# A change to a kernel

A Trainium2 kernel in raw Bass. Each change is traced through the code before it is run; then its result is given, and at the end why.

## The inputs

From the reference program:

~~~python
D_MODEL = 1024
BATCH = 1
SEQ = 512
DEPTH = 1
DEC_BATCH = 8
DEC_SEQ = 4
PAST_LEN = 4096
PAGE_SIZE = 128
MIX_WIDTH = 2 * D_MODEL
SSD_WIDTH = MIX_WIDTH // 2
SSD_HEAD_DIM = 64
SSD_HEADS = SSD_WIDTH // SSD_HEAD_DIM
SSD_GROUPS = 2
SSD_STATE = 64
SSD_CHUNK = 128
SSD_CONV_DIM = SSD_WIDTH + 2 * SSD_GROUPS * SSD_STATE
LRU_WIDTH = MIX_WIDTH - SSD_WIDTH
LRU_BLOCKS = 16
LRU_BLOCK_DIM = LRU_WIDTH // LRU_BLOCKS
LRU_C = 8.0
CONV_W = 4
IN_PROJ_DIM = SSD_WIDTH + SSD_CONV_DIM + SSD_HEADS + 2 * LRU_WIDTH
PEER_HEADS = 8
PEER_KEYS = 128
PEER_EXPERTS = PEER_KEYS * PEER_KEYS
PEER_TOPK = 16
PEER_QDIM = 256
PEER_HALF = PEER_QDIM // 2
PEER_BLOCK = 256
PLE_DIM = 256
EPS = 1e-6
kernel_name = 'hymba_ssd_rglru_peer_step'
~~~

The reference program's inputs, by name, type and shape:

~~~text
x_prompt: float32 [1, 512, 1024]
x_sample: float32 [8, 4, 1024]
state_ssd: float32 [1, 8, 16, 64, 64]
state_ssd_conv: float32 [1, 8, 3, 1280]
state_lru: float32 [1, 8, 1024]
state_lru_conv: float32 [1, 8, 3, 1024]
p_prompt: float32 [1, 1, 512, 256]
p_sample: float32 [1, 8, 4, 256]
norm_mix: float32 [1, 1024]
w_in: float32 [1, 1024, 4368]
conv_ssd_w: float32 [1, 4, 1280]
conv_ssd_b: float32 [1, 1280]
dt_bias: float32 [1, 16]
a_log: float32 [1, 16]
d_skip: float32 [1, 16]
norm_ssd: float32 [1, 1024]
conv_lru_w: float32 [1, 4, 1024]
conv_lru_b: float32 [1, 1024]
w_rgate: float32 [1, 16, 64, 64]
b_rgate: float32 [1, 1024]
w_igate: float32 [1, 16, 64, 64]
b_igate: float32 [1, 1024]
lru_lambda: float32 [1, 1024]
norm_lru: float32 [1, 1024]
w_out: float32 [1, 2048, 1024]
norm_ffn: float32 [1, 1024]
peer_wq: float32 [1, 1024, 2048]
peer_keys: float32 [1, 8, 2, 128, 128]
peer_u: float32 [1, 16384, 1024]
peer_v: float32 [1, 16384, 1024]
norm_ple_gate: float32 [1, 1024]
w_ple_gate: float32 [1, 1024, 1024]
w_ple_proj: float32 [1, 256, 1024]
norm_ple_out: float32 [1, 1024]
norm_final: float32 [1024]
~~~

## The kernel

This version passes the check below. Parts that the changes do not touch are left out, as marked.

~~~python
import concourse.bass as bass
from concourse import mybir
from contextlib import ExitStack
F32 = mybir.dt.float32
F32R = mybir.dt.float32r
BF16 = mybir.dt.bfloat16
U32 = mybir.dt.uint32
ALU = mybir.AluOpType
ACT = mybir.ActivationFunctionType
AX = mybir.AxisListType
ds = bass.ds
P = 128
D = 1024
ND = D // P
NP = 512
NB, LB = 8, 4
T = NP + NB * LB
HT = T // 2
CW = 4
NH, HD, NS, NG = 16, 64, 64, 2
HG = NH // NG
# ... lines 22 to 28 left out
PH, PK, TK = 8, 128, 16
NDB = NC
DT = NP - P
NIT = 2 * PH + PK
# ... lines 33 to 35 left out
UITEM = [m for m in range(NIT) if m not in QITEM]
GTK = 32
NGB = DT // GTK
NU = DT // 4
# ... lines 40 to 42 left out
XL0, GA0, ZZ0, XB0, OL0, OS0 = 1, 9, 17, 25, 35, 43
NW = OS0 + ND
# ... lines 45 to 68 left out
class Shared:
    def __init__(self, nc, ctx):
        self.nc, self.ctx, self.named = nc, ctx, {}
        base = (nc.sbuf_base + 63) // 64 * 64
        (self.h, self.ident, self.ones, self.par, self.epsc), self.free = plan(
            nc, base, ("h", [P, ND, T], F32), ("ident", [P, P], F32), ("ones", [P, P], F32),
            ("par", [P, NCOL], F32), ("epsc", [P, 1], F32))
        self.free = (self.free + 63) // 64 * 64
        self.PS = ctx.enter_context(nc.psum_tensor("PS", [P, 8, 512], F32))
# ... lines 78 to 81 left out
    def pair(self, s, m=P):
        return self.PS[0:m, 2 * s:2 * s + 2, 0:HT]
# ... lines 84 to 86 left out
    def norm_act(self, a, r, src, sq, rstd, ready=None, more=0):
        S = self.sem
        for k in range(ND):
            if r * ND + k >= 2:
                a.wait_ge(S("sq_free"), r * ND + k - 1)
            if ready:
                a.wait_ge(S(ready), more + k + 1)
            a.activation(sq[:, k % 2, :], src[:, k, :], ACT.Square).then_inc(S("sq_ready"), 1)
        a.wait_ge(S("sq_free"), (r + 1) * ND)
        if r >= 1:
            a.wait_ge(S("normed"), r * ND)
        a.activation(halves(rstd[:, :]), self.pair(3), ACT.Sqrt, scale=1.0 / D, bias=self.epsc[:, 0:1]
                     ).then_inc(S("root"), 1)
    def norm_pe(self, pe, r, sq):
        S = self.sem
        for k in range(ND):
            pe.wait_ge(S("sq_ready"), r * ND + k + 1)
            for q in range(2):
                m = pe.matmul(self.pair(3)[:, q, :], self.ones[:, :], sq[:, k % 2, q * HT:(q + 1) * HT],
                              start=(k == 0), stop=(k == ND - 1))
            m.then_inc(S("sq_free"), 1)
    def norm_dve(self, v, r, src, dst, g, rstd):
        S = self.sem
# ... lines 110 to 115 left out
class Ring:
    def __init__(self, nc, sh, uw, vn, start):
        self.S, self.uw, self.vn = sh.sem, uw, vn
        (self.Rw, self.Rh, self.Rl), self.end = plan(
            nc, start, ("Rw", [P, 4, D], F32), ("Rh", [P, 4, D], F32R), ("Rl", [P, 4, D], F32R))
    def load(self, sp, m):
        q = m % 4
        if m >= 4:
            sp.wait_ge(self.S("rhi"), m - 3)
            sp.wait_ge(self.S("rlo"), m - 3)
        src = self.uw[m, :, :, :].rearrange("p k j -> p (k j)") if m < NIT else self.vn[(m - NIT) * P:(m - NIT + 1) * P, :]
        sp.dma_start(self.Rw[:, q, :], src).then_inc(self.S("rw%d" % q), 16)
    def hi(self, a, m):
        q = m % 4
        a.wait_ge(self.S("rw%d" % q), 16 * (m // 4 + 1))
        if m >= 4:
            a.wait_ge(self.S("wmm"), m - 3)
        a.copy(self.Rh[:, q, :], self.Rw[:, q, :]).then_inc(self.S("rhi"), 1)
    def lo(self, v, m):
        q = m % 4
        v.wait_ge(self.S("rhi"), m + 1)
        v.tensor_tensor(self.Rl[:, q, :], self.Rw[:, q, :], self.Rh[:, q, :].bitcast(F32), ALU.subtract
                        ).then_inc(self.S("rlo"), 1)
def mixer(nc, sh, ring, x, wm, par, head, w_rg, w_ig, conv_in, s0, lru0, ssd_p, ssd_s, conv_o, lru_o):
    S, PS, pair, col = sh.sem, sh.PS, sh.pair, sh.col
    h, ident, ones, epsc, par_sb = sh.h, sh.ident, sh.ones, sh.epsc, sh.par
    SL = ND * T * 4
    def at(name, offset, shape, dt=F32):
        return nc.alloc_sbuf_tensor_at(name, shape, dt, offset=offset)
    def after(offset, size):
        return offset + (size + 63) // 64 * 64
    (xl, gg, sq, cin, cout, mask, mask2, TM, nacm, lv, lo_), A2 = plan(
        nc, sh.free, ("xl", [P, ND, T], F32), ("gg", [P, ND, T], F32), ("sq", [P, 2, T], F32),
        ("cin", [P, NXC, NB, CW - 1], F32), ("cout", [P, NXC, 27], F32), ("mask", [P, P], F32),
        ("mask2", [2 * 32, 32], F32), ("TM", [P, 3, NC, NH], F32), ("nacm", [P, NC, NH], F32),
        ("lv", [P, 7, ND], F32), ("lo", [P, ND, 1 + NB], F32))
    assert A2 <= sh.free + RING_AT
    A2 = sh.free + RING_AT
    AT = A2 + 2 * SL
    A3 = AT + 2 * SL
    (Wr, Whi, Wlo), A4 = plan(nc, A3, ("Wr", [P, 2, ND, P], F32), ("Whi", [P, 2, ND, P], F32R),
                              ("Wlo", [P, 2, ND, P], F32R))
    A5 = A4 + SL
    A6 = A5 + NXS * T * 4
    A7 = after(A6, 4 * PADT * 4)
    (Btok, rstd, AZ, l0, lt, spl, hv, segm, smS, eS, selJ, gmask, dec), end = plan(
        nc, A7, ("Btok", [P, NC, P], F32), ("rstd", [P, T], F32), ("AZ", [NH, 3, 2, 32], F32),
        ("l0", [P, ND, NB], F32), ("lt", [P, 4, NB], F32), ("spl", [P, 2, ND], F32), ("hv", [NH, 4], F32),
        ("segm", [64, NB], F32), ("smS", [64, 3, HG], F32), ("eS", [64, HG], F32), ("selJ", [NH, HG], F32),
        ("gmask", [NH, NG], F32), ("dec", [P, NC, HG], F32))
    xn = at("xn", A2 + SL, [P, ND, T])
    xhi = at("xhi", A2, [P, ND, T], F32R)
    xlo = at("xlo", A2 + SL, [P, ND, T], F32R)
    ylh = at("ylh", sh.free, [P, ND, T], F32R)
    yll = at("yll", sh.free + SL, [P, ND, T], F32R)
    ig = at("ig", AT, [P, ND, T])
    av = at("av", AT + SL, [P, 4, T])
    th = at("th", AT + SL + SL // 2, [P, 4, T])
    rg = at("rg", A5, [P, ND, T])
    dtw = at("dtw", A5, [NH, 6, T])
    smask = at("smask", A5 + 6 * T * 4, [NH, T])
    wr = at("wr", A4, [P, ND, P])
    wi = at("wi", A4 + 4096, [P, ND, P])
    dts, acs, eacs, wts = [at(nm, A4 + 8192 + q * T * 4, [NH, T]) for q, nm in
                           enumerate(("dts", "acs", "eacs", "wts"))]
    sz = at("sz", A4, [P, ND, T])
    xs = at("xs", A5, [P, NXS, T])
    xpad = at("xpad", A6, [P, 2, PADT])
    ctmp = at("ctmp", A6 + (2 * PADT * 4 + 31) // 32 * 32, [P, 2, PADT])
    (XZ, CZ, BZ, Ls, xdS, yoS, t1, CBs, CBm), _ = plan(
        nc, AT, ("XZ", [P, ND, 64], F32), ("CZ", [P, NB * 64 + 64], F32), ("BZ", [P, 64], F32),
        ("Ls", [64, HG, 32], F32), ("xdS", [64, HG * HD], F32), ("yoS", [64, HG * HD], F32),
        ("t1", [P, ND, 32], F32), ("CBs", [64, 32], F32), ("CBm", [P, NC, NG, P], F32))
    LA = AT + 14976
    assert _ <= LA, _ - AT
    L = [at("L0", LA, [P, NH, P]), at("L1", LA + 8192, [P, NH, P]),
         at("L2", A2, [P, NH, P]), at("L3", A2 + 8192, [P, NH, P])]
    s0s = at("s0s", LA, [P, HG, NB, HD])
    (xwS, ces), _ = plan(nc, LA + 16384, ("xwS", [64, HG * HD], F32), ("ces", [P, HG, 32], F32))
    assert _ <= A3, _ - A3
    (xdt, xw, ST, stt, BTb), _ = plan(
        nc, A2 + 16384, ("xdt", [P, NH * HD], F32), ("xw", [P, NH * HD], F32), ("ST", [P, 2, HG * HD], F32),
        ("stt", [P, HG * HD], F32), ("BTb", [64, NB, P], F32))
    assert _ <= AT
    sq8 = at("sq8", A2, [P, ND, T])
    sq8l = at("sq8l", AT + SL, [P, ND, T])
    ce = at("ce", A6, [P, 2, HG, P])
# ... lines 203 to 208 stand in the diff
    eacd = nc.dram_tensor("eacd", [NC, NH, P], F32, kind="Internal").ap()
    acss = nc.dram_tensor("acss", [NH, 32], F32, kind="Internal").ap()
    eacss = nc.dram_tensor("eacss", [NH, 32], F32, kind="Internal").ap()
    def conv_of(n):
        return n - XL0 if XL0 <= n < GA0 else n - XB0 + ND if XB0 <= n < OL0 else None
    def chan(i):
        return NXS + i if i < ND else XBT[i - ND]
    def chunk(c):
        return slice(c * P, (c + 1) * P)
    def sync(sp):
        def load(n):
            if n >= 2:
                sp.wait_ge(S("wlo"), n - 1)
# ... lines 222 to 236 left out
        for n in range(2, NW):
            load(n)
            if n == 4:
                sp.wait_ge(S("const"), 28)
                for w_sb, w_in in ((wr, w_rg), (wi, w_ig)):
                    for q in range(2):
                        sp.dma_start(w_sb[q * 64:q * 64 + 64, :, q * 64:q * 64 + 64],
# ... lines 244 to 263 left out
            if n == 38:
# ... lines 265 to 267 left out
                sp.wait_ge(S("mm"), OL0)
# ... lines 269 to 281 left out
        sp.wait_ge(S("mm"), OS0 + 5)
# ... lines 283 to 287 left out
    def pool(g):
        k = S("const")
        g.memset(ones[:, :], 1.0).then_inc(k, 1)
# ... lines 291 to 315 left out
        for q in range(2):
            r = slice(q * 32, q * 32 + 32)
# ... lines 318 to 324 left out
        for q in range(2):
            r = slice(q * 32, q * 32 + 32)
# ... lines 327 to 360 left out
    def tensor(pe):
        def pair_free(n):
# ... lines 363 to 365 left out
            elif i is not None:
                pe.wait_ge(S("evac"), 3 * (i + 1))
            elif n < ZZ0:
                pe.wait_ge(S("gze"), n - GA0 + 1)
            elif n < XB0:
                pe.wait_ge(S("gze"), n - GA0 + 1)
            elif n < OS0:
                pe.wait_ge(S("ole"), n - OL0 + 1)
            else:
# ... lines 375 to 388 stand in the diff
                    pe.wait_ge(S("sll"), ND + k + 1)
# ... lines 390 to 398 stand in the diff
            if m >= 1:
                pe.wait_ge(S("sig"), 2 * m)
            for w_sb, b in ((wr, 2), (wi, 3)):
                for q in range(2):
                    r = pe.matmul(pair(b)[:, q, :], w_sb[:, m, :], xl[:, m, q * HT:(q + 1) * HT],
                                  start=True, stop=True)
            r.then_inc(S("rg_mm"), 1)
        def token_scalars():
            pe.wait_ge(S("sig"), 2 * ND)
            pe.wait_ge(S("spv"), 33)
            pe.wait_ge(S("const"), 28)
            for q, src in enumerate((acs, dts, wts)):
                for c in range(NC):
                    pe.transpose(PS[:, 4, (q * NC + c) * NH:(q * NC + c + 1) * NH], src[:, chunk(c)],
                                 ident[0:NH, 0:NH])
# ... lines 414 to 416 left out
        def sums(r, k, src):
            pe.wait_ge(S("sq_ready"), r * ND + k + 1)
            for q in range(2):
                m = pe.matmul(pair(3)[:, q, :], ones[:, :], src[:, q * HT:(q + 1) * HT],
                              start=(k == 0), stop=(k == ND - 1))
            m.then_inc(S("sq_free"), 1)
# ... lines 423 to 428 left out
        def cb():
            pe.wait_ge(S("act_c"), 2 * (ND + 2))
            pe.wait_ge(S("tmv"), 5)
            for c in range(NC):
                for g in range(NG):
                    r = slice(g * 64, g * 64 + 64)
# ... lines 435 to 461 left out
        def outputs(c):
# ... lines 463 to 470 left out
            for hd in range(NH):
# ... lines 472 to 475 left out
                if c >= 1:
                    r = slice(g * 64, g * 64 + 64)
# ... lines 478 to 488 left out
        def sample_outputs():
# ... lines 490 to 492 left out
            for hd in range(NH):
                g, j = hd // HG, hd % HG
                q = hd % 2
                r = slice(g * 32, g * 32 + 32)
# ... lines 497 to 504 left out
        def sample_turn():
            pe.wait_ge(S("sad"), 1)
            for jj in range(4):
                m = pe.transpose(PS[:, 7, jj * 64:(jj + 1) * 64], yoS[:, jj * P:(jj + 1) * P], ident[0:64, 0:64])
            m.then_inc(S("ymm"), 1)
        def sample_state(b):
            pe.wait_ge(S("xdw"), 4 * NC + 2)
            pe.wait_ge(S("cbm"), 4)
            pe.wait_ge(S("sad"), 5)
            if b >= 2:
# ... lines 515 to 522 stand in the diff
            if n == ZZ0 + 1:
                token_scalars()
            if n == 26:
                for k in range(ND):
                    sums(1, k, sq8l[:, k, :])
            if n == 28:
                b_tokens()
            if n == 30:
                cb()
            if n == 32:
# ... lines 533 to 547 left out
            if OS0 <= n < OS0 + 4:
                sample_state(2 * (n - OS0))
                sample_state(2 * (n - OS0) + 1)
            if n == OS0:
# ... lines 552 to 557 left out
        for q in range(2):
            m = pe.matmul(pair(3)[:, q, :], ones[:, :], sqa[:, q * HT:(q + 1) * HT], start=True, stop=False)
        pe.wait_ge(S("sq_ready"), 4 * ND)
        for q in range(2):
            m = pe.matmul(pair(3)[:, q, :], ones[:, :], sq[:, (ND - 1) % 2, q * HT:(q + 1) * HT], start=False,
                          stop=True)
        m.then_inc(S("sq_free"), ND)
    def scalar(a):
        def hi(n):
            s = n % 2
            a.wait_ge(S("wf%d" % s), 16 * (n // 2 + 1))
            if n >= 2:
                a.wait_ge(S("mm"), n - 1)
            a.copy(Whi[:, s, :, :], Wr[:, s, :, :]).then_inc(S("whi"), 1)
        def conv_in_(i, n):
            s = i % 2
            a.wait_ge(S("mm"), n + 1)
# ... lines 575 to 580 left out
            a.copy(xpad[:, s, CW - 1:CW - 1 + HT], pr[:, 0, 0:HT]).then_inc(S("evac"), 1)
            a.copy(xpad[:, s, CW - 1 + HT:PADP], pr[:, 1, 0:NP - HT]).then_inc(S("evac"), 1)
            a.copy(xpad[:, s, PADP:PADT].rearrange("p (b t) -> p b t", b=NB)[:, :, CW - 1:],
                   pr[:, 1, NP - HT:HT].rearrange("p (b t) -> p b t", b=NB)).then_inc(S("evac"), 1)
# ... lines 585 to 590 left out
        def conv_out(i):
            s = i % 2
            func, dst = (ACT.Copy, xl[:, i, :]) if i < ND else (ACT.Silu, xs[:, chan(i), :])
# ... lines 594 to 601 left out
        def sigmoids(m):
            a.wait_ge(S("rg_mm"), m + 1)
            a.activation(halves(rg[:, m, :]), pair(2), ACT.Sigmoid, bias=col("b_r", m)).then_inc(S("sig"), 1)
            a.activation(halves(ig[:, m, :]), pair(3), ACT.Sigmoid, bias=col("b_i", m)).then_inc(S("sig"), 1)
# ... lines 606 to 619 left out
        def square(r, k, dst, src):
            a.activation(dst, src, ACT.Square).then_inc(S("sq_ready"), 1)
        def norm_root(r, dst):
            a.wait_ge(S("sq_free"), (r + 1) * ND)
            a.activation(halves(dst), pair(3), ACT.Sqrt, scale=1.0 / D, bias=epsc[:, 0:1]).then_inc(S("root"), 1)
        def exps(c):
            a.wait_ge(S("lmin"), c + 1)
            for hd in range(NH):
                m = a.activation(L[c][:, hd, :], L[c][:, hd, :], ACT.Exp, bias=nacm[:, c, hd:hd + 1])
            m.then_inc(S("lexp"), 1)
        a.preload_act_table(ACT.Sqrt)
        a.wait_ge(S("const"), 2)
# ... lines 632 to 638 stand in the diff
        norm_root(0, rstd[:, :])
        for k in range(ND):
            a.wait_ge(S("normed"), k + 1)
            a.copy(xhi[:, k, :], xn[:, k, :]).then_inc(S("xhi"), 1)
        for n in range(1, NW + 1):
            p = n - 1
            i = conv_of(p)
            if i is not None:
                if i not in (0, ND):
# ... lines 648 to 651 left out
            if GA0 <= p < ZZ0:
                a.wait_ge(S("mm"), p + 1)
                a.copy(halves(gg[:, p - GA0, :]), pair(p % 2)).then_inc(S("gze"), 1)
            if ZZ0 <= p < XB0:
                a.wait_ge(S("mm"), p + 1)
# ... lines 657 to 659 left out
                a.copy(halves(sz[:, p - ZZ0, :]), pair(p % 2)).then_inc(S("gze"), 1)
            if 2 <= n + 1 < NW:
# ... lines 662 to 702 left out
            if n == 19:
# ... lines 704 to 708 left out
                a.copy(TM[:, :, :, :], PS[:, 4, 0:3 * NC * NH].rearrange("p (q c h) -> p q c h", q=3, c=NC)
                       ).then_inc(S("tmv"), 1)
                a.copy(smS[:, :, :], PS[0:64, 5, 0:3 * HG].rearrange("p (q j) -> p q j", q=3)).then_inc(S("tmv"), 1)
                a.mul(nacm[:, :, :], PS[:, 4, 0:NC * NH].rearrange("p (c h) -> p c h", c=NC), -1.0
# ... lines 713 to 761 left out
            if n == 42:
# ... lines 763 to 765 left out
                a.activation(sq8[:, :, NP:T], xs[:, 0:ND, NP:T], ACT.Square).then_inc(S("sq_ready"), ND)
# ... lines 767 to 769 left out
            if n == NW - 1:
                for m in range(3):
                    ring.hi(a, m)
            if n >= OS0 + 2:
                d = n - OS0 - 2
# ... lines 775 to 777 left out
                square(3, d, sq[:, d % 2, :], h[:, d, :])
        a.wait_ge(S("ose"), 2 * ND)
        a.wait_ge(S("sqa"), ND - 3)
        square(3, ND - 1, sq[:, (ND - 1) % 2, :], h[:, ND - 1, :])
        ring.hi(a, 3)
    def vector(v):
        w = S("spv")
        def lo(n):
            s = n % 2
            v.wait_ge(S("whi"), n + 1)
            v.tensor_tensor(Wlo[:, s, :, :], Wr[:, s, :, :], Whi[:, s, :, :].bitcast(F32), ALU.subtract
                            ).then_inc(S("wlo"), 1)
        def conv(i):
            s = i % 2
            v.wait_ge(S("cv0"), i + 1)
            for k in range(1, CW):
                if k > 1:
                    v.wait_ge(S("cv"), 3 * i + k - 1)
                v.scalar_tensor_tensor(out=ctmp[:, s, 0:NCV], in0=xpad[:, s, k:k + NCV],
                                       scalar=col("conv_w", k * NXC + chan(i)), in1=ctmp[:, s, 0:NCV],
                                       op0=ALU.mult, op1=ALU.add).then_inc(S("cv"), 1)
        def xlo_(k):
            v.wait_ge(S("xhi"), k + 1)
            v.tensor_tensor(xlo[:, k, :], xn[:, k, :], xhi[:, k, :].bitcast(F32), ALU.subtract).then_inc(S("xlo"), 1)
        def gate_x(m):
            v.wait_ge(S("sig"), 2 * (m + 1))
            v.tensor_tensor(ig[:, m, :], ig[:, m, :], xl[:, m, :], ALU.mult).then_inc(S("igx"), 1)
        def one_minus(m):
# ... lines 806 to 810 left out
            v.scalar_tensor_tensor(out=th[:, q, :], in0=rg[:, m, :], scalar=1.0, in1=th[:, q, :], op0=ALU.add,
                                   op1=ALU.mult).then_inc(S("l1ma"), 1)
        def scan_in(m0):
# ... lines 814 to 821 left out
            v.tensor_tensor(ig[:, m0:m0 + 4, NP:T:LB], ig[:, m0:m0 + 4, NP:T:LB], lt[:, :, :], ALU.add
                            ).then_inc(u, 1)
            v.memset(av[:, :, NP:T:LB], 0.0).then_inc(u, 1)
        def scan(m):
            v.wait_ge(S("lsi"), m // 4 * 7 + 7)
            v.tensor_tensor_scan(out=rg[:, m, :], data0=av[:, m % 4, :], data1=ig[:, m, :], initial=0.0,
                                 op0=ALU.mult, op1=ALU.add).then_inc(S("scan"), 1)
# ... lines 829 to 843 left out
        def l_min(c):
            v.wait_ge(S("ab%d" % (c // 2)), 32)
            v.wait_ge(S("tmv"), 3)
            v.tensor_tensor(L[c][:, :, :], L[c][:, :, :],
                            TM[:, 0, c, :].unsqueeze(2).broadcast_to([P, NH, P]), ALU.min).then_inc(S("lmin"), 1)
# ... lines 849 to 862 left out
        def state_add(c):
# ... lines 864 to 868 left out
            else:
# ... lines 870 to 876 left out
                v.tensor_tensor(st(c), s3, new, ALU.add).then_inc(S("stu"), 1)
# ... lines 878 to 883 left out
        def y_add(c):
            v.wait_ge(S("ymm"), c + 1)
            v.wait_ge(S("szs"), 2)
            for b in range(2):
                for t in range(4 * b, 4 * b + 4):
                    m = v.scalar_tensor_tensor(out=xs[:, t, chunk(c)], in0=xs[:, t, chunk(c)], scalar=col("d_skip", t),
                                               in1=PS[:, 4 + b, (t % 4) * P:(t % 4 + 1) * P], op0=ALU.mult, op1=ALU.add)
# ... lines 891 to 895 left out
        def lru_add(d):
            n = OL0 + d
            v.wait_ge(S("mm"), n + 1)
            hs = halves(h[:, d, :])
            v.tensor_tensor(hs, hs, pair(n % 2), ALU.add).then_inc(S("ole"), 1)
        def ssd_add(d):
            n = OS0 + d
            v.wait_ge(S("mm"), n + 1)
# ... lines 904 to 906 left out
            v.tensor_tensor(halves(tmp[:, :]), pair(n % 2), halves(rstdB[:, :]), ALU.mult).then_inc(S("ose"), 1)
            v.wait_ge(S("ose"), 2 * d + 1)
            v.wait_ge(S("ole"), d + 1)
            v.tensor_tensor(h[:, d, :], h[:, d, :], tmp[:, :], ALU.add).then_inc(S("ose"), 1)
# ... lines 911 to 913 left out
        def ssd_lo(k, part):
            t = slice(0, NP) if part == 0 else slice(NP, T)
            if part == 0:
                v.wait_ge(S("shl"), 2 * k + 2)
            else:
                v.wait_ge(S("shl"), 2 * ND + k + 1)
                v.wait_ge(S("sq_ready"), 3 * ND)
            v.scalar_tensor_tensor(out=yl[:, k, t], in0=xs[:, k, t], scalar=col("norm_ssd", k),
                                   in1=yh[:, k, t].bitcast(F32), op0=ALU.mult, op1=ALU.subtract).then_inc(S("sll"), 1)
        def square_add(d):
            v.wait_ge(S("sq_ready"), 3 * ND + d + 1)
            if d >= 2:
                v.wait_ge(S("sqa"), d - 1)
            v.tensor_tensor(sqa[:, :], sq[:, 0, :] if d == 1 else sqa[:, :], sq[:, d % 2, :], ALU.add
                            ).then_inc(S("sqa"), 1)
        def sample_add(b):
# ... lines 930 to 935 stand in the diff
        recip(0, rstd[:, :])
        v.wait_ge(S("rst"), 1)
        for k in range(ND):
            v.scalar_tensor_tensor(out=xn[:, k, :], in0=h[:, k, :], scalar=col("norm_mix", k), in1=rstd[:, :],
                                   op0=ALU.mult, op1=ALU.mult).then_inc(S("normed"), 1)
            if k >= 1:
                xlo_(k - 1)
        xlo_(ND - 1)
        for n in range(1, NW + 1):
# ... lines 945 to 961 left out
            if OL0 <= p < OS0:
                lru_add(p - OL0)
            if 2 <= n + 1 < NW:
                lo(n + 1)
            if n == 1:
                v.wait_ge(S("small_in"), 48)
                v.wait_ge(S("mm"), 1)
                v.tensor_scalar(halves(dts[:, :]), pair(0, NH), hv[:, 0:1], None, ALU.add).then_inc(S("dt_v"), 1)
            if n == 3:
                bufs = (lambda q: dtw[:, q, :], lambda q: lv[:, q, :])
                v.wait_ge(S("spa"), 5)
                for b in bufs:
                    v.tensor_scalar(b(1), b(0), 1.0, None, ALU.add).then_inc(w, 1)
# ... lines 975 to 988 left out
            if n == 5:
# ... lines 990 to 995 left out
                for b in bufs:
                    v.tensor_tensor(b(5), b(5), b(4), ALU.add).then_inc(w, 1)
# ... lines 998 to 1000 left out
                v.scalar_tensor_tensor(out=dts[:, :], in0=dts[:, :], scalar=0.0, in1=dtw[:, 5, :], op0=ALU.max,
                                       op1=ALU.add).then_inc(w, 1)
                v.tensor_tensor(lv[:, 5, :], lv[:, 5, :], lv[:, 6, :], ALU.add).then_inc(w, 1)
# ... lines 1004 to 1008 left out
                v.tensor_tensor_scan(out=acs[:, :], data0=smask[:, :], data1=dtw[:, 4, :], initial=0.0, op0=ALU.mult,
                                     op1=ALU.add).then_inc(w, 1)
                v.wait_ge(w, 24)
                a3 = acs[:, 0:NP].rearrange("h (c l) -> h c l", c=NC)
                v.tensor_tensor(wts[:, 0:NP].rearrange("h (c l) -> h c l", c=NC),
                                a3[:, :, P - 1:P].broadcast_to([NH, NC, P]), a3, ALU.subtract).then_inc(S("spv"), 1)
                a3 = acs[:, NP:T].rearrange("h (b l) -> h b l", b=NB)
                v.tensor_tensor(wts[:, NP:T].rearrange("h (b l) -> h b l", b=NB),
                                a3[:, :, LB - 1:LB].broadcast_to([NH, NB, LB]), a3, ALU.subtract).then_inc(S("spv"), 1)
# ... lines 1018 to 1052 left out
            if n == 29:
                v.wait_ge(S("zc"), 3)
                v.wait_ge(S("act_c"), 2 * (ND + 2))
                for q in range(NG):
                    r = slice(q * 64, q * 64 + 64)
# ... lines 1058 to 1097 left out
            if n == 41:
# ... lines 1099 to 1107 left out
                v.tensor_tensor(t4, t4, PS[:, 4:6, 0:P].rearrange("p g (j l) -> p g j l", j=4), ALU.add
                                ).then_inc(S("sad"), 1)
            if n == 42:
                v.wait_ge(S("ymm"), NC + 2)
                v.wait_ge(S("sad"), 3)
                v.tensor_tensor(t4, t4, PS[:, 7, 0:256].rearrange("p (j g l) -> p g j l", j=4, g=NG), ALU.add
# ... lines 1114 to 1120 left out
                v.wait_ge(S("ymm"), NC + 1)
                v.wait_ge(S("abs"), 64)
                v.tensor_tensor(s0s[:, :, :, :], s0s[:, :, :, :],
                                ces[:, :, LB - 1:32:LB].unsqueeze(3).broadcast_to([P, HG, NB, HD]), ALU.mult
                                ).then_inc(S("s0d"), 1)
                v.wait_ge(S("s0d"), 1)
            if n == OS0 + 1:
                recip(2, rstdB[:, :])
                v.sem_inc(S("normed"), ND)
            if OS0 < n <= OS0 + 4:
# ... lines 1131 to 1143 stand in the diff
    S, PS, pair, h, ident = sh.sem, sh.PS, sh.pair, sh.h, sh.ident
    def after_mixer(e):
        for name, n in (("mm", NW), ("ose", 2 * ND), ("out_s", 16 * 3), ("sp_out", 16), ("root", 4)):
            e.wait_ge(S(name), n)
    (gd, dots, coef, idxU, xtok, Xh, Xl), R0 = plan(
        nc, sh.free, ("gd", [P, IDC], F32), ("dots", [P, IDC], F32), ("coef", [P, IDC], F32), ("idxU", [P, IDC], U32),
        ("xtok", [P, D], F32), ("Xh", [P, ND, T], F32R), ("Xl", [P, ND, T], F32R))
    assert R0 <= sh.free + RING_AT
    Rh, Rl = ring.Rh, ring.Rl
    (Ab, ug, yacc, yaccS, xtokS, fold), R0 = plan(
        nc, ring.end, ("Ab", [P, 4, DT], F32), ("ug", [P, 4, D], F32), ("yacc", [P, D], F32), ("yaccS", [P, D], F32),
        ("xtokS", [P, D], F32), ("fold", [P, 32], F32))
    sh.yaccS, sh.fold = yaccS, fold
# ... lines 1157 to 1167 left out
    (gs, ijg, iota, iotaX), _ = plan(
        nc, max(R2, e_), ("gs", [P, NDB - 1, 3, P], F32), ("ijg", [P, 3, DT], F32), ("iota", [P, PK], F32),
        ("iotaX", [P, TK, 64], BF16))
    (Aoh, Boh, stg, Asq, ijn), g_ = plan(
        nc, R0, ("Aoh", [P, 4, 4, PK], F32), ("Boh", [P, 2, 8, PK], F32), ("stg", [P, 2, PK, GTK], F32), ("Asq", [P, 2, PK], F32), ("ijn", [P, DT], F32))
    assert g_ <= max(R2, e_)
    (Aq, Gq0, Hh, Hl), _ = plan(
        nc, R0, ("Aq", [P, 3, 4, DT], F32), ("Gq0", [P, NGB, 8 * GTK], F32),
        ("Hh", [P, 2, 4, DT], F32R), ("Hl", [P, 2, 4, DT], F32R))
    Gq = [Gq0, nc.alloc_sbuf_tensor_at("Gq1", [P, NGB, 8 * GTK], F32, offset=sh.free + 4 * 640 + 4 * D + 4 * ND * T)]
    gates = nc.dram_tensor("gates", [NGB, P, PK, GTK], F32, kind="Internal").ap()
    acts = nc.dram_tensor("acts", [PK, P, DT], F32, kind="Internal").ap()
    VI = NIT
    NALL = NIT + PK
# ... lines 1182 to 1189 left out
    def head_at(n, at):
        return HEAD_AT.index(n - at) if n - at in HEAD_AT else None
# ... lines 1192 to 1203 left out
    def sync(sp):
# ... lines 1205 to 1222 left out
        for m in range(4, NALL + 8):
# ... lines 1224 to 1229 left out
            if m == NIT + 70:
                early[0](sp)
            if m == NIT + 6:
                sp.wait_ge(S("wmm"), NIT)
# ... lines 1234 to 1255 left out
        p.memset(yaccS[:, :], 0.0).then_inc(S("cst"), 1)
        p.wait_ge(S("cst"), 4)
        for r in range(2 * IDC):
            if r % 80 == 0 and r < IDC:
                p.wait_ge(S("idx"), r // 80 + 1)
            need(p, "sdt", r - 3)
            p.indirect_dma_start(out=ug[:, r % 4, :], out_offset=None, in_=un if r < IDC else vn,
                                 in_offset=bass.IndirectOffsetOnAxis(ap=idxU[:, r % IDC:r % IDC + 1], axis=0)
                                 ).then_inc(S("gt%d" % (r % 4)), 16)
# ... lines 1265 to 1277 stand in the diff
                    for f in range(2):
                        r = pe.matmul(pair(1)[:, f, :], w_sb[:, q, w], x_sb[:, k, f * HT:(f + 1) * HT],
                                      start=first, stop=last)
            r.then_inc(S("wmm"), 1)
        def u_item(m, g):
            q = m % 4
            pe.wait_ge(S("rlo"), m + 1)
            need(pe, "glu", g - 1)
            out = PS[:, g % 2, 0:DT]
            for k in range(ND):
                w = slice(k * P, (k + 1) * P)
                pe.matmul(out, Rh[:, q, w], Xh[:, k, P:NP], start=(k == 0), stop=False)
                pe.matmul(out, Rh[:, q, w], Xl[:, k, P:NP], start=False, stop=False)
                r = pe.matmul(out, Rl[:, q, w], Xh[:, k, P:NP], start=False, stop=(k == ND - 1))
            r.then_inc(S("wmm"), 1)
        def v_item(m):
            q, g = m % 4, m - VI
            pe.wait_ge(S("rlo"), m + 1)
            pe.wait_ge(S("hlo"), g // 4 + 1)
            hh, hl = Hh[:, (g // 4) % 2, g % 4, :], Hl[:, (g // 4) % 2, g % 4, :]
            for d in range(ND):
                out = PS[:, d, P:NP]
                w = slice(d * P, (d + 1) * P)
                pe.matmul(out, Rh[:, q, w], hh, start=(g == 0), stop=False)
                pe.matmul(out, Rh[:, q, w], hl, start=False, stop=False)
                r = pe.matmul(out, Rl[:, q, w], hh, start=False, stop=(g == PK - 1))
                if g == PK - 1:
                    pe.transpose(PS[:, d, 0:P], yacc[:, w], ident[:, :]).then_inc(S("fin"), 1)
            r.then_inc(S("wmm"), 1)
        def token_rows():
            pe.wait_ge(S("root"), 4)
            pe.wait_ge(S("x4"), 1)
            for k in range(ND):
                m = pe.transpose(PS[:, 4 + k // 4, (k % 4) * P:(k % 4 + 1) * P], xf[:, k, 0:P], ident[:, :])
            m.then_inc(S("xt"), 1)
            for k in range(ND):
                m = pe.transpose(PS[:, 6 + k // 4, (k % 4) * P:(k % 4 + 1) * P], ug[:, 0, k * P:(k + 1) * P],
                                 ident[:, :])
            m.then_inc(S("xt"), 1)
# ... lines 1317 to 1332 left out
                for q in range(3):
                    m = pe.transpose(PS[:, 4 + b, q * P:(q + 1) * P], gs[:, b, q, :], ident[:, :])
                m.then_inc(S("gtp"), 1)
        def gate_unit(j):
            pe.wait_ge(S("ga"), j + 1)
            pe.wait_ge(S("gaa"), 2 * j + 2)
            pe.wait_ge(S("gb"), j // 2 + 1)
            need(pe, "gev", j - 1)
            for u in range(4):
                t = 4 * (j % 2) + u
# ... lines 1343 to 1355 stand in the diff
                turns()
            for j in units(n):
                gate_unit(j)
        pe.wait_ge(S("glu"), PK)
        pe.wait_ge(S("gev"), NU)
        for n in range(NIT, NALL):
            if n == NALL - 1:
                pe.wait_ge(S("sdt"), 2 * IDC)
            v_item(n)
    def scalar(a):
        a.wait_ge(S("sq_free"), 4 * ND)
        a.activation(halves(rstd[:, :]), pair(3), ACT.Sqrt, scale=1.0 / D, bias=sh.epsc[:, 0:1]).then_inc(S("root"), 1)
        a.preload_act_table(ACT.Gelu_apprx_tanh)
        def q_out(n, i):
            a.wait_ge(S("wmm"), n + 1)
            need(a, "scm", i - 1)
            a.copy(halves(qT[:, i % 2, :]), pair(1)).then_inc(S("qev"), 1)
        def u_out(n, g):
            a.wait_ge(S("wmm"), n + 1)
            need(a, "as%d" % (g % 4), 16 * (g // 4))
            a.activation(Ab[:, g % 4, :], PS[:, g % 2, 0:DT], ACT.Gelu_apprx_tanh).then_inc(S("glu"), 1)
        def score_out(hd):
            q, r = hd // 4, slice(32 * (hd % 4), 32 * (hd % 4) + 32)
# ... lines 1379 to 1406 left out
        def h_hi(i):
            a.wait_ge(S("hfd"), i + 1)
            need(a, "wmm", VI + 4 * (i - 1) if i >= 2 else 0)
# ... lines 1410 to 1415 left out
        for k in range(ND):
            a.wait_ge(S("normed"), 3 * ND + k + 1)
            a.copy(Xh[:, k, :], xf[:, k, :]).then_inc(S("xs"), 1)
        a.wait_ge(S("out_s"), 16 * 3)
        for n in range(NIT):
# ... lines 1421 to 1441 left out
            if n == NIT - 1:
                h_hi(0)
        for n in range(NIT, NALL):
            if n + 4 < NALL:
                ring.hi(a, n + 4)
            if n == NIT + 100:
# ... lines 1448 to 1454 left out
    def vector(v):
# ... lines 1456 to 1458 left out
        def x_lo(k):
            v.wait_ge(S("xs"), k + 1)
            v.tensor_tensor(Xl[:, k, :], xf[:, k, :], Xh[:, k, :].bitcast(F32), ALU.subtract).then_inc(S("xl"), 1)
        for k in range(ND):
            v.scalar_tensor_tensor(out=xf[:, k, :], in0=h[:, k, :], scalar=sh.col("norm_ffn", k), in1=rstd[:, :],
# ... lines 1464 to 1473 left out
        def topk(hd, part):
# ... lines 1475 to 1497 left out
            elif part == 3:
                a_, b_ = m16[:, 0:nb, 0, :], m16[:, 0:nb, 1, :]
                v.tensor_tensor(cand[:, 0:nb, 0:16], a_[:, :, 0:1].broadcast_to([P, nb, 16]), b_, ALU.add).then_inc(tc, one())
                v.tensor_tensor(cand[:, 0:nb, 16:72].rearrange("p b (x y) -> p b x y", x=7),
                                    a_[:, :, 1:8].unsqueeze(3).broadcast_to([P, nb, 7, 8]),
                                    b_[:, :, 0:8].unsqueeze(2).broadcast_to([P, nb, 7, 8]), ALU.add).then_inc(tc, one())
                v.tensor_tensor(cand[:, 0:nb, 72:80], a_[:, :, 8:16], b_[:, :, 0:1].broadcast_to([P, nb, 8]),
                                    ALU.add).then_inc(tc, one())
# ... lines 1506 to 1532 left out
        def decode(g):
# ... lines 1534 to 1548 left out
            v.tensor_scalar(tu[:, 3, :], t, -1.0, 0.0, ALU.add, ALU.max).then_inc(tc, one())
            v.wait_ge(tc, ntc[0])
            v.tensor_tensor(ab[:, 0, :], tu[:, 3, :], tu[:, 2, :], ALU.add).then_inc(tc, one())
# ... lines 1552 to 1554 left out
            v.tensor_tensor(ab[:, 1, :], tu[:, 0, :], tu[:, 1, :], ALU.add).then_inc(tc, one())
            v.wait_ge(tc, ntc[0])
        def tree(e, out):
            for m in (8, 4, 2):
                v.tensor_tensor(e[:, :, 0:m, :], e[:, :, 0:m, :], e[:, :, m:2 * m, :], ALU.add).then_inc(tc, one())
                v.wait_ge(tc, ntc[0])
            v.tensor_tensor(out, e[:, :, 0, :], e[:, :, 1, :], ALU.add).then_inc(tc, one())
        def lookup(g, b):
# ... lines 1563 to 1572 left out
            else:
# ... lines 1574 to 1581 left out
                v.scalar_tensor_tensor(out=idxU[:, 80 * g:80 * g + 80], in0=ij0[:, 0, :], scalar=float(PK),
                                           in1=ij0[:, 1, :], op0=ALU.mult, op1=ALU.add).then_inc(tc, one())
        def softmax(g):
            v.wait_ge(S("cf"), g + 1)
            sm = tu[:, 4, :]
            v.tensor_reduce(gm[:, 0, 0:16].rearrange("p (b h) -> p b h", b=NDB),
                                std(sm).rearrange("p b k h -> p b h k"), AX.X, ALU.add).then_inc(tc, one())
            v.tensor_reduce(gm[:, 0, 16:17], sm[:, NDB * 64:], AX.X, ALU.add).then_inc(tc, one())
# ... lines 1590 to 1625 left out
        def row(r):
# ... lines 1627 to 1629 left out
            if r < IDC:
                v.tensor_tensor_reduce(ug[:, q, :], ug[:, q, :], (xtok if own else xtokS)[:, :], 1.0, 0.0, ALU.mult,
                                       ALU.add, dots[:, c:c + 1]).then_inc(S("sdt"), 1)
            else:
                y = yacc if own else yaccS
                v.wait_ge(S("sdt"), r)
                v.scalar_tensor_tensor(out=y[:, :], in0=ug[:, q, :], scalar=coef[:, c:c + 1],
                                       in1=y[:, :], op0=ALU.mult, op1=ALU.add).then_inc(S("sdt"), 1)
        v.wait_ge(S("cst"), 4)
        for n in range(NALL):
# ... lines 1640 to 1659 left out
            if n == 3:
                v.tensor_reduce(fold[:, :], ident[:, :].rearrange("p (q t) -> p t q", q=4), AX.X, ALU.add
# ... lines 1662 to 1671 left out
            if n == NIT + 101:
                early[2](v)
            if n == NIT - 2:
                h_full(0)
            if n == NIT - 1:
# ... lines 1677 to 1687 left out
        for d in range(ND):
            v.wait_ge(S("fin"), d + 1)
            v.tensor_tensor(h[:, d, 0:NP], h[:, d, 0:NP], PS[:, d, :], ALU.add).then_inc(S("add"), 1)
        v.wait_ge(S("fin"), ND + 1)
        v.tensor_tensor(h[:, :, NP:T], h[:, :, NP:T], PS[:, 6, 0:256].rearrange("p (k t) -> p k t", k=ND), ALU.add
                        ).then_inc(S("fo"), ND)
    return sync, pool, tensor, scalar, vector
def closing(nc, sh, pT, w_plg, w_plp, y):
    S, PS, pair, h, ones = sh.sem, sh.PS, sh.pair, sh.h, sh.ones
    NALL = NIT + PK
    def at(name, offset, shape, dt=F32):
        return nc.alloc_sbuf_tensor_at(name, shape, dt, offset=offset)
    F0 = sh.free + 4 * 4 * IDC
    F1 = F0 + 4 * KP * T
    praw, plo = at("ple_raw", F0, [P, KP, T]), at("ple_lo", F0, [P, KP, T], F32R)
    phi = at("ple_hi", F0 + 4 * D + 4 * ND * T + 4 * NGB * 8 * GTK, [P, KP, T], F32R)
    wpr, wpl = at("wp_raw", F1, [P, KP, D]), at("wp_lo", F1, [P, KP, D], F32R)
    wph = at("wp_hi", F1 + 4 * KP * D, [P, KP, D], F32R)
    A0 = sh.free + RING_AT
    B0 = A0 + 3 * 16 * D + 4 * 4 * DT
    C0 = B0 + 16 * D
    D0 = C0 + 3 * 4 * D + 128
    E0 = D0 + 4 * 3 * 4 * DT + 4 * NGB * 8 * GTK + 2 * 4 * 8 * DT
    spots = [E0, B0, B0 + 8 * D] + [A0 + 8 * D * q for q in range(5)]
    Wr = [at("cw_raw%d" % n, o + 4 * D, [P, ND, P]) for n, o in enumerate(spots)]
    Wl = [at("cw_lo%d" % n, o + 4 * D, [P, ND, P], F32R) for n, o in enumerate(spots)]
    Wh = [at("cw_hi%d" % n, o, [P, ND, P], F32R) for n, o in enumerate(spots)]
    assert E0 + 8 * D <= nc.sbuf_usable_end
    (tmp, gbuf, sq, sqa, rstdF), _ = plan(
        nc, A0 + 40 * D, ("c_tmp", [P, 2, HT], F32), ("c_gate", [P, 2, HT], F32), ("c_sq", [P, 4, HT], F32),
        ("c_sqa", [P, 2, HT], F32), ("c_rstdF", [P, 2, HT], F32))
    assert _ <= B0
    (rstdG, rstdO), _ = plan(nc, C0, ("c_rstdG", [P, 2, HT], F32), ("c_rstdO", [P, 2, HT], F32))
    (xhi, xlo, pp), _ = plan(
        nc, D0, ("c_xhi", [P, ND, T], F32R), ("c_xlo", [P, ND, T], F32R), ("c_pp", [P, ND, T], F32))
    assert _ <= E0
    (mv, yb, sq5), _ = plan(
        nc, sh.free, ("c_mv", [P, ND, T], F32), ("c_y", [P, ND, T], F32), ("c_sq5", [P, ND, HT], F32))
    assert _ <= A0
    BANK = [4, 5, 0, 1, 2, 3]
    def half(t, q):
        return t[:, q * HT:(q + 1) * HT]
    def gate_bank(i):
        return PS[:, BANK[i % 6], 0:HT]
    def early_sync(sp):
        sp.wait_ge(S("wmm"), NIT)
# ... lines 1734 to 1738 left out
    def early_scalar(a):
        a.wait_ge(S("wmm"), NIT)
# ... lines 1741 to 1754 left out
    def sync(sp):
# ... lines 1756 to 1758 left out
        sp.wait_ge(S("wmm"), NALL)
# ... lines 1760 to 1769 left out
    def tensor(pe):
        def ple(d):
            pe.wait_ge(S("cwlo"), 2)
            if d < 3:
                pe.wait_ge(S("add"), 2 * d + 2)
            else:
                pe.wait_ge(S("plg"), d - 2)
            w = slice(d * P, (d + 1) * P)
            for k in range(KP):
                for w_sb, x_sb, first, last in ((wph, phi, k == 0, False), (wph, plo, False, False),
                                                (wpl, phi, False, k == KP - 1)):
                    for q in range(2):
                        m = pe.matmul(pair(d % 3)[:, q, :], w_sb[:, k, w], half(x_sb[:, k, :], q),
                                      start=first, stop=last)
            m.then_inc(S("plm"), 1)
        def gate(i):
# ... lines 1786 to 1791 left out
            for k in range(ND):
                if i == 0:
                    pe.wait_ge(S("clo"), k + 1)
                for w_sb, x_sb, first, last in ((Wh[n], xhi, k == 0, False), (Wh[n], xlo, False, False),
                                                (Wl[n], xhi, False, k == ND - 1)):
                    m = pe.matmul(gate_bank(i), w_sb[:, k, :], half(x_sb[:, k, :], q), start=first, stop=last)
            m.then_inc(S("plm"), 1)
        def total(q, src, first, last):
            return pe.matmul(PS[:, 6 + q, 0:HT], ones[:, :], src, start=first, stop=last)
        ple(0)
        pe.wait_ge(S("add"), 7)
        for k in range(ND):
            m = pe.matmul(PS[:, 6, 32 * k:32 * k + 32], sh.yaccS[:, k * P:(k + 1) * P], sh.fold[:, :], start=True,
# ... lines 1805 to 1824 left out
        total(1, sq[:, 3, :], False, True).then_inc(S("cpe"), 1)
# ... lines 1826 to 1831 left out
    def scalar(a):
        def ple_out(d):
            a.wait_ge(S("plm"), d + 1)
            a.copy(halves(pp[:, d, :]), pair(d % 3)).then_inc(S("plg"), 1)
# ... lines 1836 to 1843 left out
        def gated_square(i):
# ... lines 1845 to 1848 left out
            a.activation(sq[:, i % 4, :], half(mv[:, n, :], q), ACT.Square).then_inc(S("csq"), 1)
        def root(buf, src, count):
            a.wait_ge(S("cpe"), count)
            a.activation(buf, src, ACT.Sqrt, scale=1.0 / D, bias=sh.epsc[:, 0:1]).then_inc(S("root"), 1)
# ... lines 1853 to 1858 left out
        a.wait_ge(S("wmm"), NALL)
        for d in range(ND):
            a.activation(xhi[:, d, :], h[:, d, :], ACT.Copy, scale=sh.col("norm_plg", d)).then_inc(S("chi"), 1)
# ... lines 1862 to 1865 left out
        for d in range(ND):
            if d >= 2:
                a.wait_ge(S("csa"), max(1, d - 2))
            a.activation(sq[:, 2 * (d % 2):2 * (d % 2) + 2, :], halves(h[:, d, :]), ACT.Square
# ... lines 1870 to 1873 left out
        root(rstdG[:, :, :], pair(3), 1)
        a.preload_act_table(ACT.Sigmoid)
        for i in range(2 * ND):
# ... lines 1877 to 1881 left out
            if i == 11:
                a.preload_act_table(ACT.Sqrt)
                root(rstdO[:, 0, :], PS[:, 6, 0:HT], 2)
# ... lines 1885 to 1890 left out
        root(rstdO[:, 1, :], PS[:, 7, 0:HT], 3)
        root(rstdF[:, 0, :], PS[:, 6, 0:HT], 3 + ND)
        for k in range(ND):
            res_square(1, k)
        root(rstdF[:, 1, :], PS[:, 7, 0:HT], 3 + 2 * ND)
    def vector(v):
# ... lines 1897 to 1914 left out
        def square_add(i):
            q, n = i // ND, i % ND
            c = ND - 1 + i - q
            v.wait_ge(S("csq"), ND + i + 1)
            if n >= 2:
                v.wait_ge(S("csa"), c - 1)
            v.tensor_tensor(sqa[:, q, :], sq[:, (i - 1) % 4, :] if n == 1 else sqa[:, q, :], sq[:, i % 4, :], ALU.add
                            ).then_inc(S("csa"), 1)
        def residual(q, k):
            v.scalar_tensor_tensor(out=half(mv[:, k, :], q), in0=half(mv[:, k, :], q), scalar=sh.col("norm_plo", k),
                                   in1=rstdO[:, q, :], op0=ALU.mult, op1=ALU.mult).then_inc(S("csc"), 1)
            v.wait_ge(S("csc"), q * ND + k + 1)
            v.tensor_tensor(half(h[:, k, :], q), half(h[:, k, :], q), half(mv[:, k, :], q), ALU.add
                            ).then_inc(S("res"), 1)
        def final(q):
            recip(rstdF[:, q, :], 8 + q)
            for k in range(ND):
                v.scalar_tensor_tensor(out=half(yb[:, k, :], q), in0=half(h[:, k, :], q), scalar=sh.col("norm_fin", k),
                                       in1=rstdF[:, q, :], op0=ALU.mult, op1=ALU.mult).then_inc(S("yd"), 1)
        for d in range(ND):
            v.wait_ge(S("chi"), d + 1)
            v.scalar_tensor_tensor(out=xlo[:, d, :], in0=h[:, d, :], scalar=sh.col("norm_plg", d),
                                   in1=xhi[:, d, :].bitcast(F32), op0=ALU.mult, op1=ALU.subtract).then_inc(S("clo"), 1)
        w_lo(1)
        for d in range(1, ND):
# ... lines 1940 to 1942 left out
            v.tensor_tensor(sqa[:, :, :], sq[:, 0:2, :] if d == 1 else sqa[:, :, :],
                            sq[:, 2 * (d % 2):2 * (d % 2) + 2, :], ALU.add).then_inc(S("csa"), 1)
# ... lines 1945 to 1947 left out
        for i in range(2 * ND):
# ... lines 1949 to 1953 left out
            if i >= 2 and (i - 2) % ND >= 1:
                square_add(i - 2)
# ... lines 1956 to 1961 left out
        square_add(2 * ND - 2)
# ... lines 1963 to 1968 left out
def build(nc, x, wm, par, head, w_rg, w_ig, conv_in, s0, lru0, keys, uw, vn, un, pT, w_plg, w_plp, y, ssd_p, ssd_s, conv_o, lru_o):
    with ExitStack() as ctx:
        sh = Shared(nc, ctx)
        ring = Ring(nc, sh, uw, vn, sh.free + RING_AT)
        early, last = closing(nc, sh, pT, w_plg, w_plp, y)
        stages = (mixer(nc, sh, ring, x, wm, par, head, w_rg, w_ig, conv_in, s0, lru0, ssd_p, ssd_s, conv_o, lru_o),
                  experts(nc, sh, ring, keys, vn, un, early), last)
# ... lines 1976 to 1996 left out
def layout(i):
# ... lines 1998 to 2007 left out
    s3, s4 = s2 + NH, s2 + NH + D
    xbc, w_out = tiles(w[:, s1:s2]), tiles(g["w_out"][0])
    wm = np.zeros((NW, P, ND, P), np.float32)
    wm[0, :, :, 0:NH] = w[:, s2:s3].reshape(ND, P, NH).transpose(1, 0, 2)
    wm[XL0:GA0], wm[GA0:ZZ0], wm[ZZ0:XB0] = tiles(w[:, s4:]), tiles(w[:, s3:s4]), tiles(w[:, :s1])
    wm[XB0:OL0] = xbc[XBT]
    wm[OL0:OS0], wm[OS0:NW] = w_out[:, :, ND:2 * ND], w_out[:, :, 0:ND]
# ... lines 2015 to 2032 left out
    uw = np.empty((NIT, P, ND, P), np.float32)
# ... lines 2034 to 2043 left out
def kernel(**inputs):
# ... lines 2045 to 2054 left out
    ssd_state_p = r["ssd_p"].reshape(NG, NS, HG, HD).transpose(0, 2, 3, 1).reshape(1, 1, NH, HD, NS)
    ssd_state_s = r["ssd_s"].reshape(NG, NS, HG, NB, HD).transpose(3, 0, 2, 4, 1).reshape(1, NB, NH, HD, NS)
# ... lines 2057 to 2064 left out
~~~

## The check

Each version is built for the chip and then run in the instruction-level simulator with its race detector on. The run must end, and the outputs must be finite and agree with the reference within bounds. A version can fail by a data race, a semaphore race, a deadlock, NaN or inf, wrong values, a read of memory that it has not written, or a refusal by the build. The simulator fills memory that was never written with NaN and refuses most reads of bytes that still belong to an earlier tile. The race detector takes semaphore waits and drains, with what follows from them, as order. Queue order serves between TensorE's matmuls and transposes, except in the row-tile case below; on another engine it does not order a compute instruction's write after an earlier compute instruction's read, whatever the distance. It also counts as data races, when nothing orders them, two engines on one PSUM bank and 32-partition quadrant, reads included; two matmuls from different row tiles of one tiling mode into one bank and quadrant; and two Pool instructions in which different Q7 cores both read or both write the same 16 partitions, the cores being counted from each operand's start partition. A wait on an engine's compute instruction covers its earlier compute instructions. Most reads of SBUF or PSUM bytes last written under another tensor's name are refused, padding included.

## Change 1, to the kernel above

~~~diff
--- before.py
+++ after.py
@@ -203,6 +203,7 @@
     tmp = at("tmp", A6, [P, T])
     rstdB = at("rstdB", A6 + 2 * T * 4, [P, T])
     sqa = at("sqa", A6 + T * 4, [P, T])
+    sqz = at("sqz", A4, [P, T])
     yh = at("yh", A4, [P, ND, T], F32R)
     yl = at("yl", A5, [P, ND, T], F32R)
     acsd = nc.dram_tensor("acsd", [NC, NH, P], F32, kind="Internal").ap()
@@ -375,14 +376,11 @@
                 pe.wait_ge(S("ose"), 2 * (n - OS0 + 1))
         def tile(n):
             s = n % 2
-            m = NH if n == 0 else P
             b_hi, b_lo = (xhi, xlo) if n < OL0 else (ylh, yll) if n < OS0 else (yh, yl)
             pe.wait_ge(S("wlo"), n + 1)
             if n >= 2:
                 pair_free(n - 2)
             for k in range(ND):
-                if n == 0:
-                    pe.wait_ge(S("xlo"), k + 1)
                 if n == OL0:
                     pe.wait_ge(S("yll"), k + 1)
                 if n == OS0:
@@ -390,9 +388,22 @@
                 for w_sb, x_sb, first, last in ((Whi, b_hi, k == 0, False), (Whi, b_lo, False, False),
                                                 (Wlo, b_hi, False, k == ND - 1)):
                     for q in range(2):
-                        r = pe.matmul(pair(s, m)[:, q, :], w_sb[:, s, k, 0:m], x_sb[:, k, q * HT:(q + 1) * HT],
+                        r = pe.matmul(pair(s)[:, q, :], w_sb[:, s, k, :], x_sb[:, k, q * HT:(q + 1) * HT],
                                       start=first, stop=last)
             r.then_inc(S("mm"), 1)
+        def first_tiles():
+            pe.wait_ge(S("wlo"), 2)
+            for k in range(ND):
+                pe.wait_ge(S("xlo"), k + 1)
+                for n in range(2):
+                    m = NH if n == 0 else P
+                    for w_sb, x_sb, first, last in ((Whi, xhi, k == 0, False), (Whi, xlo, False, False),
+                                                    (Wlo, xhi, False, k == ND - 1)):
+                        for q in range(2):
+                            r = pe.matmul(pair(n, m)[:, q, :], w_sb[:, n, k, 0:m], x_sb[:, k, q * HT:(q + 1) * HT],
+                                          start=first, stop=last)
+                    if k == ND - 1:
+                        r.then_inc(S("mm"), 1)
         def lru_gate(m):
             pe.wait_ge(S("act_c"), 2 * (m + 1))
             pe.wait_ge(S("lw_in"), 64)
@@ -515,8 +526,12 @@
                 pe.wait_ge(S("s0d"), b)
             pe.matmul(PS[:, 4 + b % 2, :], BTb[:, b, :], xwS[:, :], start=True, stop=True).then_inc(S("stm"), 1)
         pe.wait_ge(S("const"), 2)
-        sh.norm_pe(pe, 0, sq)
-        for n in range(NW):
+        pe.wait_ge(S("sqz"), ND - 1)
+        for q in range(2):
+            m = pe.matmul(pair(3)[:, q, :], ones[:, :], sqz[:, q * HT:(q + 1) * HT], start=True, stop=True)
+        m.then_inc(S("sq_free"), ND)
+        first_tiles()
+        for n in range(2, NW):
             tile(n)
             if GA0 <= n < ZZ0:
                 lru_gate(n - GA0)
@@ -632,7 +647,7 @@
         for k in range(ND):
             a.wait_ge(S("x_in%d" % (k // 4)), 32)
             if k >= 2:
-                a.wait_ge(S("sq_free"), k - 1)
+                a.wait_ge(S("sqz"), max(1, k - 2))
             square(0, k, sq[:, k % 2, :], h[:, k, :])
         hi(0)
         hi(1)
@@ -930,6 +945,12 @@
             v.wait_ge(S("stm"), NC + b + 1)
             v.tensor_tensor(s0s[:, :, b, :], s0s[:, :, b, :], PS[:, 4 + b % 2, :].rearrange("p (j d) -> p j d", j=HG),
                             ALU.add).then_inc(S("s0d"), 1)
+        for k in range(1, ND):
+            v.wait_ge(S("sq_ready"), k + 1)
+            if k >= 2:
+                v.wait_ge(S("sqz"), k - 1)
+            v.tensor_tensor(sqz[:, :], sq[:, 0, :] if k == 1 else sqz[:, :], sq[:, k % 2, :], ALU.add
+                            ).then_inc(S("sqz"), 1)
         v.wait_ge(S("par_in"), 16)
         lo(0)
         lo(1)
@@ -1131,13 +1152,12 @@
                 sample_add(2 * (n - OS0 - 1))
                 sample_add(2 * (n - OS0 - 1) + 1)
             if n >= OS0 + 1:
+                if n >= OS0 + 3:
+                    square_add(n - OS0 - 2)
                 ssd_add(n - OS0 - 1)
-                if n >= OS0 + 4:
-                    square_add(n - OS0 - 3)
             if n == NW - 1:
                 for m in range(3):
                     ring.lo(v, m)
-        square_add(ND - 2)
         ring.lo(v, 3)
     return sync, pool, tensor, scalar, vector
 def experts(nc, sh, ring, keys, vn, un, early):
@@ -1265,13 +1285,27 @@
     def tensor(pe):
         pe.wait_ge(S("s0d"), 1 + NB)
         pe.wait_ge(S("keys_in"), 16)
+        def first_items():
+            pe.wait_ge(S("rlo"), 2)
+            for k in range(ND):
+                pe.wait_ge(S("xl"), k + 1)
+                w = slice(k * P, (k + 1) * P)
+                for w_sb, x_sb, first, last in ((Rh, Xh, k == 0, False), (Rh, Xl, False, False),
+                                                (Rl, Xh, False, k == ND - 1)):
+                    for f in range(2):
+                        r = pe.matmul(pair(1)[:, f, :], w_sb[:, 0, w], x_sb[:, k, f * HT:(f + 1) * HT],
+                                      start=first, stop=last)
+                if k == ND - 1:
+                    r.then_inc(S("wmm"), 1)
+                for w_sb, x_sb, first, last in ((Rh, Xh, k == 0, False), (Rh, Xl, False, False),
+                                                (Rl, Xh, False, k == ND - 1)):
+                    r = pe.matmul(PS[:, 0, 0:DT], w_sb[:, 1, w], x_sb[:, k, P:NP], start=first, stop=last)
+            r.then_inc(S("wmm"), 1)
         def q_item(m, i):
             q = m % 4
             pe.wait_ge(S("rlo"), m + 1)
             need(pe, "qev", i)
             for k in range(ND):
-                if i == 0:
-                    pe.wait_ge(S("xl"), k + 1)
                 w = slice(k * P, (k + 1) * P)
                 for w_sb, x_sb, first, last in ((Rh, Xh, k == 0, False), (Rh, Xl, False, False),
                                                 (Rl, Xh, False, k == ND - 1)):
@@ -1343,13 +1377,13 @@
                 out = PS[:, 2 + j % 2, u * PK:(u + 1) * PK]
                 m = pe.matmul(out, Boh[:, (j // 2) % 2, t, :], Aoh[:, j % 4, u, :], start=True, stop=True)
             m.then_inc(S("gmm"), 1)
-        for n in range(NIT):
+        first_items()
+        token_rows()
+        for n in range(2, NIT):
             if u_of(n) is None:
                 q_item(n, QITEM.index(n))
             else:
                 u_item(n, u_of(n))
-            if n == 1:
-                token_rows()
             if head_at(n, 3) is not None:
                 scores(head_at(n, 3))
             if n == TURN:
~~~

### Trace

1. The hunks, in diff order.
- New name `sqz` at `A4`, [P, T] F32: 544*4 = 2176 bytes per partition.
- `tile(n)` loses its n == 0 cases. `first_tiles()` interleaves tiles 0 and 1 over k, in pairs 0 and 1 (banks 0-3), with semaphores `wlo`, `xlo`, `mm`.
- The first norm on TensorE becomes one pair of matmuls over `sqz` into pair 3 (banks 6, 7), with `sq_free` raised by ND at once.
- The ScalarE squares wait on `sqz` instead of `sq_free`.
- VectorE adds seven accumulations into `sqz`, semaphore `sqz`.
- `square_add` moves ahead of `ssd_add`, with index n-OS0-2; the trailing call is removed.
- In experts, `first_items()` interleaves items 0 and 1 over banks 2, 3 and 0. `token_rows()` follows it, and the loop starts at 2.

2. Square ring of the first norm. ScalarE writes `sq[:, k % 2, :]`.
- k=0 and k=1 have no slot wait. k=2 overwrites slot 0 after `sqz` >= 1, and the k=1 add read both slots 0 and 1.
- k=3 overwrites slot 1, also covered by count 1. k=4 overwrites slot 0 and waits for 2, which is the add of k=2, the reader of slot 0. k=7 waits for 5, which is the add of k=5 on slot 1.
- VectorE waits `sq_ready` >= k+1 and, from k=2, `sqz` >= k-1, so the in-place accumulation waits for its predecessor.
- The chain has no cycle: add k needs square k, and square k needs add k-2 at most.

3. TensorE waits `sqz` >= ND-1 = 7, the number of adds for k=1..7, and `const` >= 2. It then sums `sqz` with start and stop both True in banks 6 and 7. The second matmul raises `sq_free` by 8. `norm_root(0)` waits (0+1)*8 = 8. The next round's `sums(1, k, ...)` adds from 8 upward, as before. The totals agree. The operands are F32 in SBUF and the output is 272 columns per bank, so the shapes are legal.

4. Who else owns the bytes of `sqz`? `A4` is the end of the weight ring, so Wr, Whi and Wlo do not overlap it. In the mixer, the other names there are `wr = at("wr", A4, [P, ND, P])` (4096 bytes), `sz`, and `yh`. The bytes A4..A4+2176 are therefore the first part of `wr`, m = 0 to 3 and some of m = 4, on all 128 partitions. `dts` starts at A4+8192 and is clear of it.

5. Is the DMA into `wr` safe? Sync issues it after `load(4)`, which waits `wlo` >= 3. `lo(2)` is issued by VectorE at n == 1, after `recip(0)` and the `xn` writes, which depend on `root`. `root` depends on `sq_free` >= 8, which follows TensorE's read of `sqz`. The DMA is therefore ordered after both the writes and the read.

6. That DMA fills only `w_sb[q*64:q*64+64, :, q*64:q*64+64]`, the two diagonal blocks. `lru_gate` contracts over all 128 partitions with `w_sb[:, m, :]`, all 128 columns. The off-diagonal blocks need zeros from another writer. The wait directly before the DMA is `sp.wait_ge(S("const"), 28)`, and `const` is the pool program's semaphore: `k = S("const")`, `g.memset(ones[:, :], 1.0).then_inc(k, 1)`. The zero fill itself is in the omitted pool lines. The printed full-width read and the `const` gate place a GpSimd memset of `wr` among those 28 increments.

7. Does anything order that memset against `sqz`? The pool hunk is untouched, so it has no wait on the new semaphore. The first increment is `ones`. Consumers of the first norm wait only `const` >= 2, and the second increment most naturally covers `epsc`, needed by `norm_root`. The VectorE adds have no `const` wait of their own; through `sq_ready` they inherit only ScalarE's `const` >= 2. A `wr` fill at any later count is not ordered before them. In the reverse direction, the pool would need a wait on `sq_free`, `root` or something later. In the old code no printed tensor occupied A4 before `wr`, so such a wait had no purpose. A hidden wait cannot be excluded outright, since lines 291-315 are omitted.

8. What would the overlap mean? VectorE writes `sqz` while GpSimd may write zeros on the same bytes: a write-write race, plus a race with TensorE's read. Even if the memset lands early in time, waits and drains are what count as order. The Trainium skill's architecture overview says that engines run in parallel and synchronise only through semaphores. If the fill landed late, it could also zero a running sum. If it landed first, `sqz` could later corrupt the off-diagonal zeros of `wr`: the adds write full rows of squares over them, and only the diagonal blocks are reloaded by DMA. So an early memset is no cure for the values either.

9. Could a memset after all `sqz` use rescue it? That requires the unseen pool wait of step 7. `lru_gate` starts at GA0 = 9, so there would be time, but no printed line asks for it.

10. `first_tiles`: `wlo` >= 2 comes from `lo(0)` and `lo(1)`, issued by VectorE before `recip(0)`, while `hi(0)` and `hi(1)` come before `norm_root`. There is no cycle. For k=0, tile 0 starts banks 0 and 1 and tile 1 starts banks 2 and 3, so each accumulation group has its own bank and start cannot clear another's bits. At k=7, `mm` becomes 1 and then 2, in order. Tile 2 then uses `pair_free(0)`.

11. `square_add` move: n runs from OS0+3 to NW = OS0+8, giving d = 1..6, the same set as before with the tail call. At n = OS0+3 it needs square 1, whose input comes from `ssd_add(1)` in the previous trip. ScalarE's last square waits `sqa` >= 5, and `square_add(5)` is the reader of slot 1. This closes.

12. `first_items`: `Rh[:, 0]` and `Rh[:, 1]` are covered by `rlo` >= 2. Item 0 uses banks 2 and 3, item 1 bank 0. `xl` is waited per k, and those values depend on the residual adds that emptied the old pairs. `wmm` rises to 1 after item 0 and 2 after item 1. `token_rows` stays after item 1. The assignment of item 0 to q and item 1 to u rests on omitted lines, though the removed `if i == 0` wait in `q_item` fits it.

13. Ranking: the schedule changes close on their counts. The weak point is `sqz` over `wr`: the pool's zero fill is unchanged and appears unordered against the VectorE adds and the TensorE read. The forecast is a data race, met early in the mixer. The remaining doubt is the omitted pool text.

Verdict before the run: it fails with a data race (chance of passing: 14 in 100).

### Result

The version failed with a data race.

~~~text
RaceCondition: Single-core race (core 0)
WRITE(sqz_175) without proper synchronization with prior op WRITE(wr_138) which is Pool instruction #17, but this WRITE is only synchronized with Pool instructions through #6.
Prior Instruction I-1760 :  PL Memset out=[dt.float32@wr_138_set:[[1024, 128], [1, 1024]]] mode=Const constant=0  update:S[const]++1
Current Instruction I-18283 : DVE TensorTensor wait:S[sq_ready]>=2 out=[dt.float32@sqz_175_set:[[544, 128], [1, 544]]] in=[dt.float32@sq_102_set:[[1088, 128], [1, 544]], dt.float32@sq_102_set+544:[[1088, 128], [1, 544]]] op=AluOpType.add  update:S[sqz]++1
~~~

## Trying a fix

Steps 6 to 8 found it: I-18283, the first add into `sqz` at `A4`, meets Pool #17, memset I-1760 of `wr`, while synchronized only through Pool #6. Waiting would still spoil `wr`'s zeros, so `sqz` needs other bytes: `A2`, those of `xhi[:, 0, :]`, not yet written.

~~~diff
--- before.py
+++ after.py
@@ -204,5 +204,5 @@
     rstdB = at("rstdB", A6 + 2 * T * 4, [P, T])
     sqa = at("sqa", A6 + T * 4, [P, T])
-    sqz = at("sqz", A4, [P, T])
+    sqz = at("sqz", A2, [P, T])
     yh = at("yh", A4, [P, ND, T], F32R)
     yl = at("yl", A5, [P, ND, T], F32R)
~~~

`sqz` takes 2176 bytes at `A2`, exactly `xhi[:, 0, :]`. ScalarE writes that row only after `norm_root(0)`, whose `sq_free` >= 8 follows TensorE's read, itself after all seven adds. `L2`, `sq8` and the ring share `A2` but belong to later phases. An early hidden writer there is unlikely, as it would also have to be ordered before `xhi`. The moved `square_add` and `first_items` have not yet been proved by a run, though their counts close. A pass is likely. Chance of passing: 88 in 100.

The patched version passed the check.

The pass confirms that `A2` is free for `sqz` during the first norm, as far as the check sees; nothing was run on a chip. The patch cures the fault and gives up no part of the change, though no run tested the other hunks alone. "Waiting would still spoil `wr`'s zeros" is too broad: a Pool wait on `sq_free` before the memset would keep them. The bytes of `rstd`, first written in `norm_root(0)`, would likely serve too.

## Why change 1 failed

The rule comes from the check and the message: where two engines write the same bytes, waits or drains must order the two writes.

Before the change no printed norm accumulator lay on `wr`. The printed first writer after the fill is Sync's DMA, behind `sp.wait_ge(S("const"), 28)`.

A chip could be harmed too (not run): a late fill can zero a running sum, and an early one leaves squares where `lru_gate` needs zeros.

The trace in hindsight. The forecast was right, with the real cause. Steps 4 to 8 decided it.

Step 2 has one false phrase: "square k needs add k-2 at most". For k=2 the wait is `max(1, k - 2)` = 1, which is the add of k=1, that is k-1. There is still no cycle.

Steps 6, 7 and 9 rested on left-out pool lines. The message confirms the memset, its `const` increment and the missing order. Step 12 left the roles of items 0 and 1 to unseen lines. The pass of the patched version, with only `sqz` moved, supports steps 3, 10, 11 and 12 in the simulator.

To carry over. When a change places a new early scratch buffer at an address reused by later tensors, check the setup memsets of those tensors as well as their later readers: a fill issued at kernel start makes the bytes live long before the tensor's first use.
